# A change to a kernel

A Trainium2 kernel in raw Bass. Each change is traced through the code before it is run; then its result is given, and at the end why.

## The inputs

From the reference program:

~~~python
D_MODEL = 2048
BATCH = 1
SEQ = 256
DEPTH = 2
CHUNK = 64
N_META = 16
N_MIXERS = 2
N_S5_LAYERS = (DEPTH + 1) // 2
N_ATT_LAYERS = DEPTH // 2
EPS = 1e-6
S5_WIDTH = D_MODEL // 2
S5_GROUP = 16
S5_GROUPS = S5_WIDTH // S5_GROUP
S5_STATE = 64
DT_MIN = 1e-3
DT_MAX = 1e-1
HEAD_DIM = 64
N_HEADS = D_MODEL // HEAD_DIM
N_KV = N_HEADS // 8
GQA = N_HEADS // N_KV
Q_WIDTH = N_HEADS * HEAD_DIM
KV_WIDTH = N_KV * HEAD_DIM
WINDOW = 128
WINDOW_CHUNKS = WINDOW // CHUNK
REL_BUCKETS = 32
REL_MAX_DIST = 128
D_FF = 4 * D_MODEL
kernel_name = "hybrid_s5_swa_sink_streaming_trunk"
~~~

The reference program's inputs, by name, type and shape:

~~~text
x: float32 [1, 256, 2048]
meta_tokens: float32 [16, 2048]
norm_mix_gain: float32 [2, 2048]
norm_mlp_gain: float32 [2, 2048]
s5_w_in: float32 [1, 2048, 1024]
s5_log_dt: float32 [1, 64]
s5_a_re: float32 [1, 64, 64]
s5_a_im: float32 [1, 64, 64]
s5_b_re: float32 [1, 64, 64, 16]
s5_b_im: float32 [1, 64, 64, 16]
s5_c_re: float32 [1, 64, 16, 64]
s5_c_im: float32 [1, 64, 16, 64]
s5_d: float32 [1, 1024]
s5_w_glu: float32 [1, 1024, 1024]
s5_b_glu: float32 [1, 1024]
s5_w_out: float32 [1, 1024, 2048]
attn_w_qkv: float32 [1, 2048, 2560]
attn_q_gain: float32 [1, 64]
attn_k_gain: float32 [1, 64]
attn_sinks: float32 [1, 32]
attn_w_o: float32 [1, 2048, 2048]
rel_bias_table: float32 [32, 32]
mlp_w1: float32 [2, 2048, 8192]
mlp_w2: float32 [2, 8192, 2048]
~~~

## The kernel

This version passes the check below. Parts that the changes do not touch are left out, as marked.

~~~python
import math
from contextlib import ExitStack
import numpy as np
import concourse.bass as bass
from concourse import mybir
F32, F32R, I32 = mybir.dt.float32, mybir.dt.float32r, mybir.dt.int32
ACT, ALU, AX = mybir.ActivationFunctionType, mybir.AluOpType, mybir.AxisListType
D, NMETA, SEQ = 2048, 16, 256
L = NMETA + SEQ
KT = D // 128
EPS = 1e-6
WIDTH, GROUPS, GCH, STATE = D // 2, 64, 16, 64
CT = WIDTH // 128
PAIRS = GROUPS // 2
CHUNKS = L // 2
HD, NH, NKV = 64, 32, 4
CHUNK, NC = 64, SEQ // 64
HEADS = NH // NKV
KEYS = 2 * CHUNK + NMETA
RING = 4
N_IN = 16
H_GLU, H_OUT, H_MLP0 = 0, 8, 24
H_QKV = H_MLP0 + 256
H_WO = H_QKV + 40
H_MLP1 = H_WO + 32
H_END = H_MLP1 + 256
G_GLU, G_OUT, G_MLP0 = 0, 2, 6
G_QKV = G_MLP0 + 48
G_WO = G_QKV + 5
# ... lines 30 to 35 stand in the diff
MAGIC = 12582912.0
MAGIC12 = MAGIC / 4096
V_GAIN, V_D, V_BGLU, V_QG, V_KG, NVEC = 0, 64, 72, 80, 81, 82
REL0 = L - 1
NREL = REL0 + CHUNK
NEG = -1.0e30
def shape_constants():
    p = np.arange(128)
    c = np.zeros((128, 6, 128), np.float32)
    c[:, 0] = np.eye(128)
    c[:, 1] = 1.0
    c[:, 2] = (p[:, None] // 64 == p[None] // 64) / 64.0
    c[:, 3] = p[:, None] // 64 == (p[None] // 16) % 2
    c[:, 4] = p[:, None] // 32 == p[None] // 32
    c[:, 5, 0:17] = 8 * np.arange(17)
    c[:, 5, 17:25] = np.arange(8)
    c[:, 5, 32:40] = p[:, None] // 16 == np.arange(8)[None]
    rel = np.arange(NREL) - REL0
    n = np.abs(rel)
    far = np.log(np.maximum(n, 1).astype(np.float32) / np.float32(8)) / np.float32(math.log(16))
    far = np.minimum(8 + (far * np.float32(8)).astype(np.int32), 15)
    bucket = np.where(rel > 0, 16, 0) + np.where(n < 8, n, far)
    onehot = (np.arange(32)[:, None] == bucket[None]).astype(np.float32)
    return c.reshape(128, 768), np.ascontiguousarray(onehot)
def trunk(nc, x, meta, g_mix, g_mlp, w_in, log_dt, a_re, a_im, b_re, b_im, c_re, c_im, d_skip,
          w_glu, b_glu, w_out, w_qkv, q_gain, k_gain, sinks, w_o, rel_table, w1, w2,
          consts, onehot, out):
    ctx = ExitStack()
    sems = {}
    def sem(name):
        if name not in sems:
            sems[name] = ctx.enter_context(nc.semaphore(name))
        return sems[name]
    def sb(name, shape, dt=F32):
        return ctx.enter_context(nc.sbuf_tensor(name, shape, dt))
    def at(offset, name, shape, dt=F32):
        with ExitStack() as st:
            if offset:
                st.enter_context(nc.sbuf_tensor(f"below_{name}", [128, offset // 4], F32))
            return st.enter_context(nc.sbuf_tensor(name, shape, dt))
    BY_CHUNK = [[1, 2], [2, CHUNKS]]
    BOTH = [[0, 2], [1, 4 * CHUNKS]]
    def twice(table, i):
        return view(table[:, 4 * i:4 * i + 4, :], BOTH)
    def by_pair(t):
        if not isinstance(t, bass.AP):
            t = t[:, :, :]
        return t.rearrange("p k (a c) -> p k a c", a=4)
    def view(ap, dims):
        return bass.AP(ap.tensor, ap.offset, [list(ap.ap[0])] + [list(d) for d in dims])
    with ctx:
        h = sb("h", [128, KT, L])
        raw = sb("raw", [128, RING, 2, 512])
        cst = sb("cst", [128, 6, 128])
        vecs = sb("vecs", [128, NVEC])
        hbglu = sb("hbglu", [128, 8])
        sinkb = sb("sinkb", [128, NH])
        var = sb("var", [128, L])
        rs0 = sb("rs0", [128, L])
        rstd = sb("rstd", [128, L])
        acc = ctx.enter_context(nc.psum_tensor("acc", [128, 8, 512], F32))
        ident, ones, block64 = cst[:, 0, :], cst[:, 1, :], cst[:, 2, :]
        mask2, mask32 = cst[:, 3, :], cst[:, 4, :]
        steps, mask8 = cst[:, 5, 0:25], cst[:, 5, 32:40]
        HG, A0, AR, WS = 0, 34816, 52224, 139264
        whi = at(WS, "whi", [128, RING, 2, 512], F32R)
        wlo = at(WS + 16384, "wlo", [128, RING, 2, 512], F32R)
        hg_hi = at(HG, "hg_hi", [128, KT, L], F32R)
        hg_lo = at(HG + 17408, "hg_lo", [128, KT, L], F32R)
        a_hi = at(A0, "a_hi", [128, CT, L], F32R)
        a_lo = at(A0 + 8704, "a_lo", [128, CT, L], F32R)
        rbuf = at(AR, "rbuf", [128, 4, L])
        asq = at(AR + 4352, "asq", [128, 4, L])
        sqb = at(AR + 8704, "sqb", [128, 4, L])
        ssq = at(AR + 13056, "ssq", [128, 4, L])
        hg = at(HG, "hg", [128, KT, L])
        wb = at(HG + 17408, "wb", [128, CT, 2, 2, 128])
        gt = at(HG + 17408, "gt", [128, CT, 2, L], F32R)
        g_hi, g_lo = gt[:, :, 0, :], gt[:, :, 1, :]
        u = at(A0, "u", [128, CT, L])
# ... lines 116 to 124 left out
        tb = at(AR + 29440, "tb", [128, 2, CHUNKS])
# ... lines 126 to 180 left out
        s_raw = [sem(f"raw_landed{k}") for k in range(RING)]
        block = ctx.enter_context(nc.Block())
        def half(h0, i):
            return h0 if i is None else h0 + 32 * i
        def load_half(sp, h0, i, src):
            if h0 >= RING:
                sp.wait_ge(sem("lo_split"), half(h0 - RING + 1, i))
            else:
                sp.wait_ge(sem("in_used"), N_IN - RING + h0 + 1)
            sp.dma_start(raw[:, h0 % RING, :, :], src).then_inc(s_raw[h0 % RING], 16)
        def split_hi(act, h0, i=None):
            k = h0 % RING
            n = 16 * ((N_IN + h0) // RING + 1)
            act.wait_ge(s_raw[k], n if i is None else n + 16 * (32 // RING) * i)
            if h0 >= RING:
                act.wait_ge(sem("half_used"), half(h0 - RING + 1, i))
            nc.scalar.activation(whi[:, k, :, :], raw[:, k, :, :], ACT.Copy).then_inc(sem("hi_split"), 1)
        def split_lo(dve, h0, i=None):
            k = h0 % RING
            dve.wait_ge(sem("hi_split"), half(h0 + 1, i))
            nc.vector.tensor_tensor(wlo[:, k, :, :], raw[:, k, :, :], whi[:, k, :, :],
                                    ALU.subtract).then_inc(sem("lo_split"), 1)
        def mm_half(pe, h0, i, bset, xh, xl, kt, cols, first, last, packed=False):
            pe.wait_ge(sem("lo_split"), half(h0 + 1, i))
            k, n_tok = h0 % RING, cols.stop - cols.start
            for n in range(4):
                for t in range(2):
                    for j, (w, xx) in enumerate(((whi, xh), (whi, xl), (wlo, xh))):
                        o = acc[:, bset + n // 2, SEQ * (n % 2):SEQ * (n % 2 + 1)] if packed \
                            else acc[:, 4 * bset + n, 0:n_tok]
                        m = nc.tensor.matmul(o, w[:, k, t, 128 * n:128 * n + 128], xx[:, kt + t, cols],
                                             start=first and t == 0 and j == 0 and not (packed and n % 2),
                                             stop=last and t == 1 and j == 2, skip_group_check=packed)
            m.then_inc(sem("half_used"), 1)
        ALLT, REAL = slice(0, L), slice(NMETA, L)
        def mm_group(pe, h0, i, g0, gi, xh, xl, halves, cols, ready=None):
            if g0 >= 2:
                pe.wait_ge(sem("group_out"), g0 - 1 if gi is None else g0 - 1 + 6 * gi)
            for j in range(halves):
                if ready:
                    ready(j)
                mm_half(pe, h0 + j, i, g0 % 2, xh, xl, 2 * j, cols, j == 0, j == halves - 1)
# ... lines 223 to 231 left out
                                 ACT.Square).then_inc(sem("sq_ready"), 1)
        def norm_dve(dve, k, g, cols):
            dve.wait_ge(sem("hg_hi_ready"), 4 * (k - 1) + g + 1)
            for t in range(4 * g, 4 * g + 4):
                last = nc.vector.scalar_tensor_tensor(
                    out=gained[k][1][:, t, cols], in0=h[:, t, cols],
                    scalar=vecs[:, V_GAIN + 16 * k + t:V_GAIN + 16 * k + t + 1],
                    in1=gained[k][0][:, t, cols], op0=ALU.mult, op1=ALU.subtract)
            last.then_inc(sem("hg_ready"), 1)
            dve.wait_ge(sem("sq_ready"), 4 * (k - 1) + g + 1)
            nc.vector.tensor_reduce(out=ssq[:, g, cols], in_=sqb[:, :, cols].rearrange("p t n -> p n t"),
                                    axis=AX.X, op=ALU.add).then_inc(sem("ssq_ready"), 1)
        def norm_pe(pe, k, bank, cols):
            n = cols.stop - cols.start
            for g in range(4):
                pe.wait_ge(sem("ssq_ready"), 4 * (k - 1) + g + 1)
                m = nc.tensor.matmul(acc[:, bank, 0:n], ones, ssq[:, g, cols], start=g == 0, stop=g == 3)
            m.then_inc(sem("stat_ready"), 1)
        chain = [0]
        def link(ins):
            chain[0] += 1
            ins.then_inc(sem("dve_chain"), 1)
            nc.vector.wait_ge(sem("dve_chain"), chain[0])
        def newton(y, v, t):
            link(nc.vector.scalar_tensor_tensor(out=t, in0=v, scalar=-0.5, in1=y, op0=ALU.mult, op1=ALU.mult))
            link(nc.vector.tensor_tensor(t, t, y, ALU.mult))
            link(nc.vector.scalar_tensor_tensor(out=y, in0=t, scalar=1.5, in1=y, op0=ALU.add, op1=ALU.mult))
        def norm_rstd_dve(dve, k, cols):
            n = cols.stop - cols.start
            bank = STAT_BANK[k]
            dve.wait_ge(sem("stat_ready"), k + 1)
            nc.vector.tensor_scalar(var[:, cols], acc[:, bank, 0:n], 1.0 / D, EPS, ALU.mult,
                                    ALU.add).then_inc(sem("var_ready"), 1)
            dve.wait_ge(sem("rs0_ready"), k + 1)
            link(nc.vector.tensor_copy(rstd[:, cols], rs0[:, cols]))
            newton(rstd[:, cols], var[:, cols], rs0[:, cols])
        def norm_rstd_act(act, k, cols):
            act.wait_ge(sem("var_ready"), k + 1)
            nc.scalar.activation(rs0[:, cols], var[:, cols], ACT.Ln).then_inc(sem("ln_ready"), 1)
            act.wait_ge(sem("ln_ready"), k + 1)
            nc.scalar.activation(rs0[:, cols], rs0[:, cols], ACT.Exp, scale=-0.5).then_inc(sem("rs0_ready"), 1)
        STAT_BANK = [4, 4 * ((G_MLP0 + 1) % 2), 4 * ((G_QKV + 1) % 2), 4 * ((G_MLP1 + 1) % 2)]
        def mlp_pe(pe, H, G, layer, c, cols):
            h0, g0 = H + 32 * c, G + 6 * c
            atok = slice(0, cols.stop - cols.start)
            k = 1 + 2 * layer
            for g in range(2):
                def ready(j):
                    if c == 0 and g == 0 and j % 2 == 0:
                        pe.wait_ge(sem("hg_ready"), 4 * (k - 1) + j // 2 + 1)
                    if c == 0 and g == 0 and j == 6:
                        pe.wait_ge(sem("group_out"), g0)
                        norm_pe(pe, k, STAT_BANK[k], cols)
                if c == 0 and g == 1:
                    pe.wait_ge(sem("var_ready"), k + 1)
                mm_group(pe, h0 + 8 * g, None, g0 + g, None, *gained[k], 8, cols, ready)
            for g in range(4):
                def ready(j):
                    if g == 0 and j % 2 == 0:
                        pe.wait_ge(sem("a_ready"), 16 * layer + 2 * c + j // 2 + 1)
                mm_group(pe, h0 + 16 + 4 * g, None, g0 + 2 + g, None, a_hi, a_lo, 4, atok, ready)
        def mm_wide(pe, h0, bset, kt, first, last):
            pe.wait_ge(sem("lo_split"), h0 + 1)
            k = h0 % RING
            for n in range(4):
                for t in range(2):
                    cols = slice(128 * n, 128 * n + 128)
                    nc.tensor.matmul(acc[:, 4 * bset + n, :], whi[:, k, t, cols], hg3[:, :, kt + t, REAL],
                                     start=first and t == 0, stop=False, skip_group_check=True)
                    m = nc.tensor.matmul(acc[:, 4 * bset + n, 0:SEQ], wlo[:, k, t, cols], hg3_hi[:, kt + t, REAL],
                                         start=False, stop=last and t == 1, skip_group_check=True)
            m.then_inc(sem("half_used"), 1)
        def mlp1_pe(pe, c):
            h0, g0 = H_MLP1 + 32 * c, G_MLP1 + 6 * c
            for g in range(2):
                def ready(j):
                    if c == 0 and g == 0 and j % 2 == 0:
                        pe.wait_ge(sem("hg_ready"), 8 + j // 2 + 1)
                    if c == 0 and g == 0 and j == 6:
                        pe.wait_ge(sem("group_out"), g0)
# ... lines 312 to 343 stand in the diff
            k = 1 + 2 * layer
            def a_count(m):
                return 16 * layer + 2 * c + m if i is None else 16 * layer + m + 2 * i
            def low(g):
                dve.wait_ge(sem("a_hi_ready"), a_count(g + 1))
# ... lines 349 to 355 stand in the diff
                    dve.wait_ge(sem("half_used"), half(h0 + j + 1, i))
                    src = acc[:, 4 * ((g0 + ends) % 2):4 * ((g0 + ends) % 2) + 4, 0:n]
                    if ends < 2:
                        if layer or ends or i is not None or c:
                            dve.wait_ge(sem("a_sq_ready"), a_count(ends))
                        if layer:
                            dve.wait_ge(sem("low_part"), a_count(ends) - 15)
                            nc.vector.tensor_tensor(rbuf[:, :, 0:n], rbuf[:, :, 0:n], src,
                                                    ALU.add).then_inc(sem("both_parts"), 1)
                            dve.wait_ge(sem("both_parts"), a_count(ends) - 15)
                            src = rbuf[:, :, 0:n]
                        nc.vector.scalar_tensor_tensor(
                            out=rbuf[:, :, 0:n], in0=src, scalar=0.0,
                            in1=view(rstd[:, cols], [[0, 4], [1, n]]),
                            op0=ALU.max, op1=ALU.mult).then_inc(sem("group_out"), 1)
                    else:
# ... lines 372 to 378 stand in the diff
                        if layer and i is None and c == 0:
                            nc.vector.tensor_copy(dst, src).then_inc(sem("group_out"), 1)
                        else:
                            nc.vector.tensor_tensor(dst, dst, src, ALU.add).then_inc(sem("group_out"), 1)
                if h0 + j + RING < H_END:
                    split_lo(dve, h0 + j + RING, i)
                if ends in (0, 1):
                    low(ends)
                if last_chunk and ends is not None and ends >= 2 and layer == 0:
                    norm_dve(dve, 2, ends - 2, ALLT)
        def bias_load(eng, k):
            bd = bias_dram
            if k < 2:
                eng.dma_start(bias_w[64 * k:64 * k + 64, :, :],
                              bass.AP(bd.tensor, REL0 - 2 * CHUNK + 1,
                                      [[1, 64], [NREL, NH], [1, 128]])).then_inc(sem("bias_landed"), 16)
            else:
                pr, par = (k - 2) // 2, k % 2
                first = REL0 - NMETA - CHUNK * (2 * pr + par + 1) + 1
                eng.dma_start(bias_m[64 * par:64 * par + 64, pr, :, :],
                              bass.AP(bd.tensor, first, [[1, 64], [NREL, NH], [1, NMETA]])).then_inc(sem("bias_landed"), 16)
        def mlp_act(act, H, G, layer, c, i, cols, last_chunk):
# ... lines 401 to 407 stand in the diff
                    split_hi(act, h0 + j + RING, i)
                if layer == 0 and c == 0 and i is None and j in BIAS_AFTER:
                    if j == BIAS_AFTER[0]:
                        act.wait_ge(sem("bias_stored"), 16)
                        act.wait_ge(sem("g_ready"), CT)
                    bias_load(act, BIAS_AFTER.index(j))
                if ends in (0, 1):
                    cnt = 16 * layer + ends + (2 * c if i is None else 2 * i)
                    if layer:
                        low = 4 * ((g0 + ends) % 2)
                        act.wait_ge(sem("half_used"), half(h0 + j + 1, i))
                        act.wait_ge(sem("a_sq_ready"), cnt)
                        nc.scalar.activation(rbuf[:, :, 0:n], acc[:, low:low + 4, n:2 * n],
                                             ACT.Copy).then_inc(sem("low_part"), 1)
                    act.wait_ge(sem("group_out"), g0 + ends + 1 if i is None else g0 + ends + 1 + 6 * i)
                    if layer or c or ends or i is not None:
                        act.wait_ge(sem("a_ready"), cnt)
                    nc.scalar.activation(asq[:, :, 0:n], rbuf[:, :, 0:n], ACT.Square).then_inc(sem("a_sq_ready"), 1)
                    act.wait_ge(sem("a_sq_ready"), cnt + 1)
                    nc.scalar.activation(a_hi[:, 4 * ends:4 * ends + 4, 0:n], asq[:, :, 0:n],
                                         ACT.Copy).then_inc(sem("a_hi_ready"), 1)
                if last_chunk and ends is not None and ends >= 2 and layer == 0:
                    norm_act(act, 2, ends - 2, ALLT, (sem("group_out"), g0 + ends + 1))
        SIN_FULL = 6.283185
        (ARE, AIM, LDT, DT, LRE, LIM, MAG, F1, SH, SN, BRE, NBIM, BIM, FRE, NFIM, FIM, AR2, NAI2, AI2, MAGT, FH, FL,
         T0, T1, T2, T3, T4) = range(27)
        ANGLE_PART = [slice(0, 8), slice(8, PAIRS)]
        def P(k):
            return prm[:, k, :]
        def raw_in(k):
            return raw[:, k, :, :].rearrange("p t (a n) -> p (t a) n", a=2)
        @block.sync
        def _(sp):
            for b in range(4):
                for tb in range(2):
                    sp.dma_start(xs[:, tb, 512 * b:512 * b + 512],
                                 x[0, 128 * tb:128 * tb + 128, 512 * b:512 * b + 512]).then_inc(sem(f"x_landed{b}"), 16)
                if b == 0:
                    sp.dma_start(ms[:, :], meta).then_inc(sem("ms_landed"), 16)
            for part, b in enumerate((b_re, b_im)):
                sp.dma_start(braw[:, part, :], b[0].rearrange("(q g) p c -> q (g p c)", g=2)).then_inc(sem("b_landed"), 16)
            for g in range(4):
                for j in range(4):
                    k = 4 * g + j
                    if k >= RING:
                        sp.wait_ge(sem("in_used"), k - RING + 1)
                    src = w_in[0][512 * j:512 * j + 512, 256 * g:256 * g + 256]
                    sp.dma_start(raw_in(k % RING), src.rearrange("(t p) n -> p t n", p=128)).then_inc(s_raw[k % RING], 16)
            def stream(h0, w, n_groups, halves, col0=0):
                for g in range(n_groups):
                    for j in range(halves):
                        src = w[256 * j:256 * j + 256, col0 + 512 * g:col0 + 512 * g + 512]
                        load_half(sp, h0 + halves * g + j, None, src.rearrange("(t p) n -> p t n", p=128))
            def stream_mlp(H, layer):
                with sp.Fori(0, 8) as c:
                    for g in range(2):
# ... lines 464 to 473 stand in the diff
            stream(H_QKV, w_qkv[0], 1, 8, D)
            stream(H_QKV + 8, w_qkv[0], 4, 8)
            for k, (g, j) in enumerate(WO_ORDER):
                src = w_o[0, 256 * j:256 * j + 256, 512 * g:512 * g + 512]
                load_half(sp, H_WO + k, None, src.rearrange("(t p) n -> p t n", p=128))
            stream_mlp(H_MLP1, 1)
            for g in range(4):
                sp.wait_ge(sem("group_out"), G_MLP1 + 44 + g + 1)
                sp.dma_start(out[0].rearrange("(b p) n -> p b n", p=128)[:, :, 512 * g:512 * g + 512],
                             out_rows[:, :, 512 * g:512 * g + 512]).then_inc(sem("out_landed"), 16)
            sp.wait_ge(sem("out_landed"), 4 * 16)
        @block.tensor
        def _(pe):
            tr = nc.tensor.transpose
            pe.wait_ge(sem("cst_landed"), 16)
            pe.wait_ge(sem("gain_landed"), 16)
            tr(acc[:, 5, 0:KT], vrow[0:KT, :], ident[0:KT, 0:KT]).then_inc(sem("gain_tr"), 1)
            pe.wait_ge(sem("dt_spread"), 1)
            for k in range(3):
                m = tr(acc[:, 4, PAIRS * k:PAIRS * (k + 1)], prow[:, k, :], ident[0:PAIRS, 0:PAIRS])
            m.then_inc(sem("par_tr"), 1)
            def x_unit(n):
                if n == 0:
                    pe.wait_ge(sem("ms_landed"), 16)
                if n % 2 == 0:
                    pe.wait_ge(sem(f"x_landed{n // 2}"), 32)
                if n >= 2:
                    pe.wait_ge(sem("x_out"), n - 1)
                for t in range(2):
                    k, bank = 2 * n + t, 2 * (n % 2) + t
                    tr(acc[:, bank, 0:NMETA], ms[:, 128 * k:128 * k + 128], ident[0:NMETA, 0:NMETA])
                    for tb in range(2):
                        m = tr(acc[:, bank, NMETA + 128 * tb:NMETA + 128 * tb + 128],
                               xs[:, tb, 128 * k:128 * k + 128], ident)
                m.then_inc(sem("x_tr"), 1)
            for n in range(6):
                x_unit(n)
            pe.wait_ge(sem("b_landed"), 32)
            pe.wait_ge(sem("par_out"), 1)
            for part in range(2):
                if part:
                    pe.wait_ge(sem("gain_out"), 1)
                for c in range(GCH):
                    m = tr(acc[:, 4 + part, PAIRS * c:PAIRS * (c + 1)], braw[:, part, c::GCH],
                           ident[0:PAIRS, 0:PAIRS])
                m.then_inc(sem("b_tr"), 1)
            x_unit(6)
            x_unit(7)
            for part in range(2):
                pe.wait_ge(sem(f"c_landed{part}"), 16 * 8)
                pe.wait_ge(sem("bt_out"), part + 1)
                for t in range(4):
                    m = tr(acc[:, 4 + part, 128 * t:128 * t + 128], craw[:, part, t, :], ident)
                m.then_inc(sem("c_tr"), 1)
            IN_BANK = [6, 0, 6, 6]
            def in_half(g, j):
                k = 4 * g + j
                if g == 0:
                    pe.wait_ge(sem("hg0_ready"), 2 * j + 2)
                if g == 1 and j == 0:
                    pe.wait_ge(sem("x_out"), 8)
                if g >= 2 and j == 0:
                    pe.wait_ge(sem("u_out"), 1 if g == 2 else 3)
                pe.wait_ge(s_raw[k % RING], 16 * (k // RING + 1))
                for n in range(2):
                    for t in range(4):
                        m = nc.tensor.matmul(acc[:, IN_BANK[g] + n, 0:L], raw_in(k % RING)[:, t, 128 * n:128 * n + 128],
                                             hg[:, 4 * j + t, :], start=j == 0 and t == 0, stop=j == 3 and t == 3)
                m.then_inc(sem("in_used"), 1)
            in_half(0, 0)
            in_half(0, 1)
            pe.wait_ge(sem("dssq_ready"), 1)
            pe.wait_ge(sem("cc_out"), 1)
            for tb in range(2):
                nc.tensor.matmul(acc[:, 4, NMETA + 128 * tb:NMETA + 128 * tb + 128], ones, dssq[:, tb, :],
                                 start=True, stop=True, skip_group_check=True)
            nc.tensor.matmul(acc[:, 4, 0:NMETA], ones[0:NMETA, :], dssq[0:NMETA, 2, 0:NMETA], start=True, stop=True,
                             skip_group_check=True).then_inc(sem("stat_ready"), 1)
            in_half(0, 2)
            in_half(0, 3)
# ... lines 554 to 580 left out
            def responses():
                pe.wait_ge(sem("wb_ready"), 4)
                pe.wait_ge(sem("dg_ready"), 1)
                for power in range(2):
                    for i in range(CT):
                        o = acc[:, 4 + power, 64 * i:64 * i + 64]
                        if power == 0:
                            nc.tensor.matmul(o, ident, dg[:, i, :], start=i == 0, stop=False, skip_group_check=True)
                        for part in range(2):
                            m = nc.tensor.matmul(o, bp[:, power, part, 128 * i:128 * i + 128],
                                                 cc[:, part, 4 * i:4 * i + 4, :],
                                                 start=power == 1 and part == 0 and i == 0, stop=part == 1,
                                                 skip_group_check=True)
                m.then_inc(sem("kd_tr"), 1)
            def s5_in(i):
# ... lines 596 to 600 left out
                for part in range(2):
                    for r in range(2):
                        for a in range(4):
                            rows = slice(32 * a, 32 * a + 32)
                            m = nc.tensor.matmul(acc[:, a, CHUNKS * part:CHUNKS * (part + 1)],
                                                 wb[rows, i, 1 - r, part, :], u[rows, i, r::2],
                                                 start=part == 0 and r == 0, stop=r == 1,
                                                 skip_group_check=True)
                m.then_inc(sem("v_ready"), 1)
            def s5_out(i):
                bank = 4 + i % 2
# ... lines 612 to 615 left out
                for r, power, s in ((0, 0, 0), (1, 1, 0), (1, 0, 1)):
                    nc.tensor.matmul(acc[:, bank, CHUNKS * r:CHUNKS * (r + 1)], kd[:, power, i, :],
                                     u[:, i, s::2], start=r == 0, stop=False, skip_group_check=True)
# ... lines 619 to 622 left out
                for r in range(2):
                    for part, zz, k in ((0, zc, 0), (1, zc, 1), (1, zs, 0), (0, zs, 1)):
                        for a in range(4):
                            m = nc.tensor.matmul(
                                acc[32 * a:32 * a + 32, bank, CHUNKS * r + 1:CHUNKS * (r + 1)],
                                ca[:, r, part, i, 32 * a:32 * a + 32], zz[i % 2][:, k, CHUNKS * a:CHUNKS * (a + 1) - 1],
                                start=False, stop=zz is zs and k == 1, skip_group_check=True)
# ... lines 630 to 648 left out
            for g in range(4):
# ... lines 650 to 652 left out
                mm_group(pe, H_OUT + 4 * g, None, G_OUT + g, None, a_hi, a_lo, 4, ALLT, ready)
            for c in range(8):
                mlp_pe(pe, H_MLP0, G_MLP0, 0, c, ALLT)
            def kv_stats():
                pe.wait_ge(sem("group_out"), G_QKV + 1)
# ... lines 658 to 666 left out
            def q_stat(n):
# ... lines 668 to 670 left out
                for pr in range(2):
                    for t in range(4):
                        m = nc.tensor.matmul(acc[:, 7, 8 * pr + 2 * t:8 * pr + 2 * t + 2],
                                             qsq[:, t, 128 * pr:128 * pr + 128], block64[:, 0::64],
                                             start=True, stop=True, skip_group_check=True)
                m.then_inc(sem("q_stat"), 1)
            def scores(s):
# ... lines 678 to 682 left out
                for t in range(4):
                    nc.tensor.matmul(acc[:, 6, 32 * t:32 * t + 32], qn[:, t, 128 * pr:128 * pr + 128],
                                     kk[:, n, :, 0:NMETA], start=True, stop=True, skip_group_check=True)
                for t in range(4):
                    for cp in range(2):
                        c = 2 * pr + cp
                        m = nc.tensor.matmul(acc[64 * cp:64 * cp + 64, 4 + t // 2, 256 * (t % 2):256 * (t % 2) + 256],
                                             qn[:, t, CHUNK * c:CHUNK * c + CHUNK],
                                             kk[:, n, :, NMETA + CHUNK * c:NMETA + CHUNK * c + 128],
                                             start=True, stop=True, skip_group_check=True)
# ... lines 693 to 704 left out
            def values(s):
# ... lines 706 to 709 left out
                for par in range(2):
                    rows = slice(64 * par, 64 * par + 64)
                    for cp in range(2):
                        o = acc[rows, 7, :].rearrange("p (t c q) -> p t c q", t=4, c=2)[:, :, cp, :]
                        nc.tensor.matmul(o, vw[:, 2 * pr + cp, n, :],
                                         ptw[:, par::2, CHUNK * cp:CHUNK * cp + CHUNK],
                                         start=cp == 0, stop=False, skip_group_check=True)
                    for t in range(4):
                        m = nc.tensor.matmul(acc[rows, 7, 128 * t:128 * t + 128], vm[:, n, 2 * t + par, :],
                                             ptm[:, :], start=False, stop=True, skip_group_check=True)
# ... lines 720 to 734 left out
            for g in range(5):
# ... lines 736 to 739 left out
                if g >= 1:
                    pe.wait_ge(sem("group_out"), G_QKV + g)
                if g == 2:
                    pe.wait_ge(sem("kv_read"), 1)
                def ready(j):
                    if g == 0 and j % 2 == 0:
                        pe.wait_ge(sem("hg_ready"), 4 + j // 2 + 1)
                    if g == 0 and j == 6:
                        pe.wait_ge(sem("group_out"), G_QKV)
# ... lines 749 to 760 left out
            for k, (g, j) in enumerate(WO_ORDER):
                if j == 0:
                    if g == 0:
                        pe.wait_ge(sem("group_out"), G_WO)
                    if g == 1:
                        pe.wait_ge(sem("s_read"), 8)
                    if g == 2:
                        pe.wait_ge(sem("group_out"), G_WO + 1)
                if g == 0 and j % 2 == 0:
                    pe.wait_ge(sem("o_ready"), j // 2 + 1)
                mm_half(pe, H_WO + k, None, WO_BANK[g], o_hi, o_lo, 2 * j, slice(0, SEQ), j == 0, j == 7, True)
# ... lines 772 to 776 left out
        def _(act):
# ... lines 778 to 793 left out
            def turns(src, dst_half, dst_full, ready, done):
                act.wait_ge(sem(ready), 1)
                nc.scalar.activation(dst_full, src, ACT.Sin, scale=SIN_FULL)
                nc.scalar.activation(dst_half, src, ACT.Sin, scale=SIN_FULL / 2).then_inc(sem(done), 1)
            def spread(dst, src, ready, n, done):
                act.wait_ge(sem(ready), n)
                for part in range(2):
                    for g in range(2):
                        ps = slice(64 * g, 64 * g + 64)
                        op = nc.scalar.activation(dst[ps, part, :].rearrange("p (q g c) -> p q g c", g=2, c=GCH)[:, :, g, :],
                                                  src[ps, part, :, :], ACT.Copy)
# ... lines 805 to 866 left out
            for i in range(CT):
                act.wait_ge(sem("y_ready"), i + 1)
                nc.scalar.activation(tb[:, :, :], y_of(i), ACT.Square, scale=math.sqrt(0.044715)).then_inc(sem("ysq_ready"), 1)
                act.wait_ge(sem("t_made"), i + 1)
                nc.scalar.activation(thb[:, :, :], tb[:, :, :], ACT.Tanh, scale=math.sqrt(2 / math.pi)).then_inc(sem("th_ready"), 1)
# ... lines 872 to 878 left out
            for j in range(8):
                split_hi(act, H_GLU + j + RING)
                if j % 4 == 3:
                    g = j // 4
                    act.wait_ge(sem("half_used"), H_GLU + j + 1)
# ... lines 884 to 889 left out
                    act.wait_ge(sem("group_out"), G_GLU + g + 1)
                    nc.scalar.activation(a_hi[:, 4 * g:4 * g + 4, :], rbuf[:, :, :], ACT.Copy,
                                         scale=0.5).then_inc(sem("z_hi_ready"), 1)
            for j in range(16):
                split_hi(act, H_OUT + j + RING)
                if j % 4 == 3:
                    norm_act(act, 1, j // 4, ALLT, (sem("group_out"), G_OUT + j // 4 + 1))
# ... lines 897 to 905 left out
            def q_squares(n):
                act.wait_ge(sem("group_out"), G_QKV + 2 + n)
# ... lines 908 to 931 left out
            def out_hi(n):
                act.wait_ge(sem("o_out"), 2 * n + 2)
                if n == 0:
                    act.wait_ge(sem("half_used"), H_WO)
# ... lines 936 to 948 left out
            for j in range(40):
# ... lines 950 to 955 left out
                split_hi(act, H_QKV + j + RING)
                g = j // 8
                if j == 7:
                    act.wait_ge(sem("group_out"), G_QKV + 1)
# ... lines 960 to 969 left out
            for j in range(32):
                split_hi(act, H_WO + j + RING)
# ... lines 972 to 976 left out
                if j in WO_ENDS:
                    norm_act(act, 3, WO_ENDS[j], REAL, (sem("group_out"), G_WO + WO_ENDS[j] + 1))
# ... lines 979 to 983 left out
        def _(pool):
# ... lines 985 to 990 left out
            rows = [(V_GAIN + 16 * k, (g_mix, g_mlp)[k % 2][k // 2].rearrange("(a b) -> a b", b=128)) for k in (1, 2, 3)]
            rows += [(V_D, d_skip[0].rearrange("(a b) -> a b", b=128)),
                     (V_BGLU, b_glu[0].rearrange("(a b) -> a b", b=128))]
            for part, c in enumerate((c_re, c_im)):
                for t in range(4):
                    for g in range(2):
                        src = c[0].rearrange("(t q g) c p -> t g q c p", t=4, g=2)[t, g]
                        pool.dma_start(craw[:, part, t, 64 * g:64 * g + 64], src).then_inc(sem(f"c_landed{part}"), 16)
            for r0, src in rows:
                pool.dma_start(vrow[r0:r0 + src.shape[0], :], src).then_inc(sem("vec_landed"), 16)
# ... lines 1001 to 1005 left out
            pool.dma_start(sinkb[:, :], bass.AP(sinks.tensor, sinks.offset, [[0, 128], [1, NH]])).then_inc(sem("sink_landed"), 16)
# ... lines 1007 to 1044 left out
        def _(dve):
# ... lines 1046 to 1053 left out
            def exp_exact(dst, src):
                x_, k_, r_, q_ = P(T0), P(T1), P(T2), P(T3)
                link(ts(x_, src, -87.0, 88.0, ALU.max, ALU.min))
# ... lines 1057 to 1068 left out
            def to_nearest(dst, src, magic=MAGIC):
                link(ts(dst, src, magic, magic, ALU.add, ALU.subtract))
# ... lines 1071 to 1119 left out
            def scale(dst, src, re, im, sign, done):
# ... lines 1121 to 1123 left out
                tt(dst[:, :, :, :], src[:, :, :, :], f_re, ALU.mult)
                link(tt(btmp[:, :, :, :], src[:, ::-1, :, :], f_im, ALU.mult))
# ... lines 1126 to 1213 left out
            def s5_cubic(i):
                dve.wait_ge(sem("ysq_ready"), i + 1)
                stt(out=tb[:, :, :], in0=tb[:, :, :], scalar=1.0, in1=y_of(i), op0=ALU.add,
# ... lines 1217 to 1249 left out
            for j in range(8):
                split_lo(dve, H_GLU + j + RING)
                if j % 4 == 3:
# ... lines 1253 to 1258 left out
                    stt(out=rbuf[:, :, :], in0=rbuf[:, :, :], scalar=1.0, in1=asq[:, :, :],
                        op0=ALU.add, op1=ALU.mult).then_inc(sem("group_out"), 1)
                    dve.wait_ge(sem("z_hi_ready"), g + 1)
                    stt(out=a_lo[:, 4 * g:4 * g + 4, :], in0=rbuf[:, :, :], scalar=0.5,
                        in1=a_hi[:, 4 * g:4 * g + 4, :], op0=ALU.mult, op1=ALU.subtract).then_inc(sem("z_ready"), 1)
            def residual(G, g, cols):
                n = cols.stop - cols.start
                dst = h[:, 4 * g:4 * g + 4, cols]
                tt(dst, dst, acc[:, 4 * ((G + g) % 2):4 * ((G + g) % 2) + 4, 0:n], ALU.add).then_inc(sem("group_out"), 1)
            for j in range(16):
                if j % 4 == 3:
                    dve.wait_ge(sem("half_used"), H_OUT + j + 1)
                    residual(G_OUT, j // 4, ALLT)
                split_lo(dve, H_OUT + j + RING)
# ... lines 1273 to 1319 left out
            def out_low(n):
                dve.wait_ge(sem("o_hi_ready"), n + 1)
                rows = (slice(None), slice(4 * n, 4 * n + 4))
                tt(o_lo[rows], o_sb[rows], o_hi[rows], ALU.subtract).then_inc(sem("o_ready"), 1)
# ... lines 1324 to 1335 left out
            for j in range(40):
# ... lines 1337 to 1339 left out
                if j % 8 == 7:
                    dve.wait_ge(sem("half_used"), H_QKV + j + 1)
                    b = 4 * ((G_QKV + g) % 2)
                    if g == 0:
                        tt(kvb[:, :, :], acc[:, b:b + 4, 0:L], view(rstd[:, :], [[0, 4], [1, L]]),
                           ALU.mult).then_inc(sem("group_out"), 1)
                        dve.wait_ge(sem("group_out"), G_QKV + 1)
# ... lines 1347 to 1351 left out
                    else:
                        if g > 1:
                            dve.wait_ge(sem("s_ready"), 2 * g - 2)
                        tt(qn[:, :, :].rearrange("p t (c q) -> p (t c) q", q=CHUNK)[:, :, ::-1],
                           acc[:, 0:2, :].rearrange("p b (c q) -> p (b c) q", q=CHUNK),
                           view(rstd[:, REAL], [[0, 4], [1, SEQ]]), ALU.mult).then_inc(sem("group_out"), 1)
                    if g == 4:
                        out_low(0)
                split_lo(dve, H_QKV + j + RING)
# ... lines 1361 to 1369 left out
                if j == 10:
                    dve.wait_ge(sem("k_root"), 1)
                    newton(ky[:, :, :], kv_[:, :, :], ksq[:, :, :])
                    for n in range(NKV):
                        ps = slice(64 * (n % 2), 64 * (n % 2) + 64)
                        for dst, src in ((slice(0, NMETA), slice(0, NMETA)), (slice(NMETA + CHUNK, None), slice(NMETA, L))):
                            op = stt(out=kk[ps, n, n % 2, dst], in0=kvb[ps, n // 2, src], scalar=vecs[ps, V_KG:V_KG + 1],
                                     in1=ky[ps, n // 2, src], op0=ALU.mult, op1=ALU.mult)
# ... lines 1378 to 1382 left out
            for j in range(32):
                if j in WO_ENDS:
                    g = WO_ENDS[j]
                    dve.wait_ge(sem("half_used"), H_WO + j + 1)
                    dst = h[:, 4 * g:4 * g + 4, REAL]
                    tt(dst, dst, acc[:, WO_BANK[g]:WO_BANK[g] + 2, :].rearrange("p b (t n) -> p (b t) n", t=2),
                       ALU.add).then_inc(sem("group_out"), 1)
                split_lo(dve, H_WO + j + RING)
# ... lines 1391 to 1417 left out
~~~

## The check

Each version is built for the chip and then run in the instruction-level simulator with its race detector on. The run must end, and the outputs must be finite and agree with the reference within bounds. A version can fail by a data race, a semaphore race, a deadlock, NaN or inf, wrong values, a read of memory that it has not written, or a refusal by the build. The simulator fills memory that was never written with NaN and refuses most reads of bytes that still belong to an earlier tile. The race detector takes semaphore waits and drains, with what follows from them, as order. Queue order serves between TensorE's matmuls and transposes, except in the row-tile case below; on another engine it does not order a compute instruction's write after an earlier compute instruction's read, whatever the distance. It also counts as data races, when nothing orders them, two engines on one PSUM bank and 32-partition quadrant, reads included; two matmuls from different row tiles of one tiling mode into one bank and quadrant; and two Pool instructions in which different Q7 cores both read or both write the same 16 partitions, the cores being counted from each operand's start partition. A wait on an engine's compute instruction covers its earlier compute instructions. Most reads of SBUF or PSUM bytes last written under another tensor's name are refused, padding included.

## Change 1, to the kernel above

~~~diff
--- before.py
+++ after.py
@@ -30,6 +30,9 @@
 G_MLP1 = G_WO + 4
 WO_ORDER = [(g, j) for g in (0, 1) for j in range(6)] + [(g, j) for g in (0, 1) for j in (6, 7)] \
     + [(g, j) for g in (2, 3) for j in range(8)]
+W2_ORDER = [(0, 0), (0, 1), (1, 0), (1, 1), (0, 2), (0, 3), (1, 2), (1, 3)] + [(g, j) for g in (2, 3) for j in range(4)]
+ENDS = ({7: 0, 15: 1, 19: 2, 23: 3, 27: 4, 31: 5},
+        {7: 0, 15: 1, **{16 + k: 2 + g for k, (g, j) in enumerate(W2_ORDER) if j == 3}})
 WO_ENDS = {WO_ORDER.index((g, 7)): g for g in range(4)}
 WO_BANK = [0, 4, 0, 2]
 BIAS_AFTER = (9, 12, 17, 20, 24, 28)
@@ -312,32 +315,32 @@
                         norm_pe(pe, 3, STAT_BANK[3], REAL)
                 if c == 0 and g == 1:
                     pe.wait_ge(sem("var_ready"), 4)
-                pe.wait_ge(sem("group_out"), g0 + g - 1)
+                pe.wait_ge(sem("group_out"), g0 + (g if c else g - 1))
                 for j in range(8):
                     ready(j)
                     mm_wide(pe, h0 + 8 * g + j, (g0 + g) % 2, 2 * j, j == 0, j == 7)
-            for g in range(4):
-                bank = 4 * ((g0 + 2 + g) % 2)
-                pe.wait_ge(sem("group_out"), g0 + 1 + g)
-                if c == 0:
+            for kk_, (g, j) in enumerate(W2_ORDER):
+                bank = 2 * g
+                if j == 0:
+                    pe.wait_ge(sem("group_out"), g0 + 1 + g // 2)
+                if j == 0 and c == 0:
                     for tb in range(2):
                         for t in range(4):
                             nc.tensor.matmul(acc[:, bank + tb, 128 * t:128 * t + 128],
                                              h[:, 4 * g + t, NMETA + 128 * tb:NMETA + 128 * tb + 128], ident,
                                              start=t == 0, stop=False, skip_group_check=True)
-                for j in range(4):
-                    if g == 0 and j % 2 == 0:
-                        pe.wait_ge(sem("a_ready"), 16 + 2 * c + j // 2 + 1)
-                    pe.wait_ge(sem("lo_split"), h0 + 16 + 4 * g + j + 1)
-                    k = (h0 + 16 + 4 * g + j) % RING
-                    for t in range(2):
-                        for tb in range(2):
-                            rows = slice(128 * tb, 128 * tb + 128)
-                            for n, (xx, w) in enumerate(((a_hi, whi), (a_lo, whi), (a_hi, wlo))):
-                                m = nc.tensor.matmul(acc[:, bank + tb, :], xx[:, 2 * j + t, rows], w[:, k, t, :],
-                                                     start=c > 0 and j == 0 and t == 0 and n == 0,
-                                                     stop=j == 3 and t == 1 and n == 2, skip_group_check=True)
-                    m.then_inc(sem("half_used"), 1)
+                if g == 0 and j % 2 == 0:
+                    pe.wait_ge(sem("a_ready"), 16 + 2 * c + j // 2 + 1)
+                pe.wait_ge(sem("lo_split"), h0 + 16 + kk_ + 1)
+                k = (h0 + 16 + kk_) % RING
+                for t in range(2):
+                    for tb in range(2):
+                        rows = slice(128 * tb, 128 * tb + 128)
+                        for n, (xx, w) in enumerate(((a_hi, whi), (a_lo, whi), (a_hi, wlo))):
+                            m = nc.tensor.matmul(acc[:, bank + tb, :], xx[:, 2 * j + t, rows], w[:, k, t, :],
+                                                 start=c > 0 and j == 0 and t == 0 and n == 0,
+                                                 stop=j == 3 and t == 1 and n == 2, skip_group_check=True)
+                m.then_inc(sem("half_used"), 1)
         def mlp_dve(dve, H, G, layer, c, i, cols, last_chunk):
             h0, g0 = (H + 32 * c, G + 6 * c) if i is None else (H, G)
             n = cols.stop - cols.start
@@ -349,7 +352,7 @@
                 nc.vector.tensor_tensor(a_lo[:, 4 * g:4 * g + 4, 0:n], asq[:, :, 0:n],
                                         a_hi[:, 4 * g:4 * g + 4, 0:n], ALU.subtract).then_inc(sem("a_ready"), 1)
             for j in range(32):
-                ends = {7: 0, 15: 1, 19: 2, 23: 3, 27: 4, 31: 5}.get(j)
+                ends = ENDS[layer].get(j)
                 if ends is not None:
                     if ends == 0 and i is None and c == 0:
                         norm_rstd_dve(dve, k, cols)
@@ -372,7 +375,7 @@
                         g = ends - 2
                         dve.wait_ge(sem("group_out"), g0 + ends - 5 if i is None else g0 + ends - 5 + 6 * i)
                         if layer:
-                            src = acc[:, 4 * ((g0 + ends) % 2):4 * ((g0 + ends) % 2) + 2, :]
+                            src = acc[:, 2 * g:2 * g + 2, :]
                             dst = out_rows[:, :, 512 * g:512 * g + 512]
                         else:
                             dst = h[:, 4 * g:4 * g + 4, cols]
@@ -401,7 +404,7 @@
             h0, g0 = (H + 32 * c, G + 6 * c) if i is None else (H, G)
             n = cols.stop - cols.start
             for j in range(32):
-                ends = {7: 0, 15: 1, 19: 2, 23: 3, 27: 4, 31: 5}.get(j)
+                ends = ENDS[layer].get(j)
                 if ends == 0 and i is None and c == 0:
                     norm_rstd_act(act, 1 + 2 * layer, cols)
                 if h0 + j + RING < H_END:
@@ -464,10 +467,9 @@
                         for j in range(8):
                             src = w1[layer, 256 * j:256 * j + 256, bass.ds(c * 1024 + 512 * g, 512)]
                             load_half(sp, H + 8 * g + j, c, src.rearrange("(t p) n -> p t n", p=128))
-                    for g in range(4):
-                        for j in range(4):
-                            src = w2[layer, bass.ds(c * 1024 + 256 * j, 256), 512 * g:512 * g + 512]
-                            load_half(sp, H + 16 + 4 * g + j, c, src.rearrange("(t p) n -> p t n", p=128))
+                    for k, (g, j) in enumerate(W2_ORDER if layer else [(g, j) for g in range(4) for j in range(4)]):
+                        src = w2[layer, bass.ds(c * 1024 + 256 * j, 256), 512 * g:512 * g + 512]
+                        load_half(sp, H + 16 + k, c, src.rearrange("(t p) n -> p t n", p=128))
             stream(H_GLU, w_glu[0], 2, 4)
             stream(H_OUT, w_out[0], 4, 4)
             stream_mlp(H_MLP0, 0)
~~~

### Trace

1. The hunks in order.
   - Constants: adds W2_ORDER (16 entries, g 0 and 1 interleaved) and ENDS, one table per layer.
   - mlp1_pe, w1 part: the group_out wait goes from `g0 + g - 1` to `g0 + (g if c else g - 1)`.
   - mlp1_pe, w2 part: the loop follows W2_ORDER. The bank goes from `4 * ((g0 + 2 + g) % 2)` to `2 * g`. The group_out wait goes from `g0 + 1 + g` to `g0 + 1 + g // 2`, at j == 0 only. The lo_split count and ring slot use kk_.
   - mlp_dve: `ends` comes from ENDS[layer], and the layer-1 source becomes `acc[:, 2 * g:2 * g + 2, :]`.
   - mlp_act: `ends` comes from ENDS[layer].
   - stream_mlp: w2 tiles are loaded in W2_ORDER for layer 1, plain order for layer 0.

2. Tables. In W2_ORDER the positions with j == 3 are (0,3) at 5, (1,3) at 7, (2,3) at 11, (3,3) at 15. ENDS[1] is therefore {7:0, 15:1, 21:2, 23:3, 27:4, 31:5}. ENDS[0] equals the old dict, so layer 0 keeps its behaviour. The order of ends 0 to 5 is still increasing, so group_out counts still map to groups g0 to g0+5.

3. Loads. Does the SP load the tile that PE consumes at each half? SP loads `w2[... c*1024 + 256*j ..., 512*g ...]` into half H+16+k for k, (g, j) in W2_ORDER. PE at kk_ reads slot (h0+16+kk_) % RING and uses `xx[:, 2 * j + t, rows]`. The pairing holds for every k. For layer 0 the list comprehension gives (0,0), (0,1), ... as before; its g and j are local to the comprehension, and the outer loop rebinds both afterwards.

4. Group numbers. G_MLP0 = 6, G_QKV = 54, G_WO = 59, and `G_MLP1 = G_WO + 4` = 63. So g0 = 63 + 6c: 63 at c=0, 69 at c=1, 105 at c=7, odd for every c. In w1, `mm_wide(..., (g0 + g) % 2, ...)` with `acc[:, 4 * bset + n, :]` puts g=0 in bset 1, banks 4 to 7, and g=1 in bset 0, banks 0 to 3. The old w2 banks agree with that parity: g=0 had bank 4 behind group_out 64, once w1 group 0 had left.

5. w1 wait. At c=0, g=0 it is 62 as before, with banks 4 to 7. WO groups use banks 0, 4, 0, 2 onward; the one in banks 4 and 5 is g=1, out at 61. At c=0, g=1 the wait is 63, so WO has all gone. At c=1, g=0 the wait is 69, so every w2 group of chunk 0 has been evacuated, including g=3 in banks 6 and 7. At c=1, g=1 the wait is 70. No bank of the previous chunk is overwritten early.

6. w2 g=0: which banks, and who last used them? `bank = 2 * g` = 0, so banks 0 and 1, and g=1 takes banks 2 and 3. By step 4 those four banks hold w1 group 1 of this same chunk. Its readers are these.
   - DVE at j=15, ends=1: `src = acc[:, 4 * ((g0 + ends) % 2):...+4, 0:n]` is banks 0 to 3, (63+1) % 2 = 0, read by the `tensor_tensor` that adds it to rbuf.
   - ACT at j=15, ends=1: `low = 4 * ((g0 + ends) % 2)` = 0, reading `acc[:, low:low + 4, n:2 * n]` with Copy into rbuf.
   Only after both, at the later `group_out` increment, does the count reach g0+2 = 65.

7. Does the PE wait for 65 before writing banks 0 and 1? At kk_=0, (g, j) = (0, 0), it executes `pe.wait_ge(sem("group_out"), g0 + 1 + g // 2)` = 64. That count is reached when w1 group 0 (banks 4 to 7) has been scaled on DVE. It says nothing of w1 group 1.

8. Could another wait supply the missing order? At c=0 the very next instructions are the identity matmuls into `acc[:, bank + tb, ...]`, start=True at t == 0, with nothing between them and the group_out wait. They sit behind the last `mm_wide` of w1 group 1 in queue order only, and that matmul's half_used increment is what lets DVE and ACT begin their reads. So no wait stands between the PE writes and those reads.

9. For c > 0 the remaining waits before the first write are `a_ready >= 16 + 2c + 1` and `lo_split >= h0 + 17`. The a_ready count comes from low(0), called in DVE's j=7 iteration. The lo_split count comes from `split_lo(dve, h0 + j + RING, i)` at j=12, as 12+4 = 16. Both precede DVE's j=15 iteration, so neither covers the reads. The halves for kk_=1 and kk_=2 need DVE j=13 and 14, also too early. Only kk_=3, half h0+19, is split in iteration j=15 after the ends block.

10. Consequence. After w1's sixteenth half, PE proceeds straight to bank 0. At the same time DVE waits `half_used >= h0 + 16`, then low_part; ACT waits the same half_used and reads. PE writes and ACT/DVE reads of banks 0 to 3 are unordered, same bytes and same quadrants. The Trainium skill's PSUM page says that a TensorE write with a reader on the same bank and quadrant raises PSUM_COLLISION, with no arbitration. The values would suffer too: with start=True the bank's sums are overwritten before ReLU sees them.

11. w2 g=2 and g=3: banks 4 to 7, wait g0+2 = 65. These banks held w1 group 0, out at 64. That part is ordered.

12. DVE sources for w2: ends=2..5 gives g=0..3 and `acc[:, 2 * g:2 * g + 2, :]`, the banks PE wrote. At j=21 it waits half_used h0+22, that is kk_=5 = (0,3). At j=23 it is kk_=7 = (1,3). Both match, and the shape stays [128, 2, 512].

13. Deadlock? DVE at j=15 needs half_used h0+16, from w1 alone. PE at kk_=4, (0,2), needs a_ready 16+2c+2, from low(1) in the same DVE iteration, after its ends block. PE at (2,0) needs group_out g0+2, also from there. Next chunk's w1 needs g0+6, from DVE j=31, which needs half_used h0+32 already issued by PE. No cycle appears.

14. Accumulation flags under interleaving: g=0 and g=1 are open together but in banks 0, 1 and 2, 3, so a start in bank 2 clears no bit of bank 0. At c=0 the preload's t == 0 start clears each bank once. New operands are of the same kinds as before. Nothing in the diff is a build matter.

15. Weighing. The wait of 64 is one short for banks 0 to 3, which w1 group 1 still occupies because g0 is odd. It is met first at c=0 with the identity matmuls, and on every schedule the accesses lack an order. Wrong values would follow from the same fault, but the detector should meet the race at those accesses first. The forecast is a data race on PSUM between TensorE and ScalarE or VectorE.

Verdict before the run: it fails with a data race (chance of passing: 3 in 100).

### Result

The version failed with a data race.

~~~text
PsumBankConflict: PSUM bank conflict (core 0): Activation READ(acc) and the earlier PE WRITE(acc) both use PSUM bank 0, partitions 0-31, and nothing orders them: the earlier instruction is PE instruction #9740 and engine Activation is only synchronized with PE instructions through #9729.
Prior Instruction I-11235 :  PE Matmult out=[dt.float32@acc_set:[[4096, 128], [1, 512]]] in=[dt.float32r@wlo_set:[[4096, 128], [1, 512]], dt.float32r@a_hi_set:[[2176, 128], [1, 128]]] start_tensor_calc=False stop_tensor_calc=False tile_size=(128, 128) tile_position=(0, 0) 
Current Instruction I-16129 : ACT Activation wait:S[a_sq_ready]>=17 out=[dt.float32@rbuf_set:[[1088, 128], [272, 4], [1, 256]]] in=[dt.float32@acc_set+256:[[4096, 128], [512, 4], [1, 256]], 0, 1, 0] func=ActivationFunctionType.Copy  update:S[low_part]++1
~~~

## Trying a fix

Steps 6, 7 and 10 hold: a_sq_ready>=17 marks ACT's c=0, ends=1 read in bank 0; PE's a_hi/wlo matmul (#9740) lacks order past #9729. The count 64 frees banks 4 to 7; placing g 0 and 1 there keeps the early start.

~~~diff
--- before.py
+++ after.py
@@ -321,5 +321,5 @@
                     mm_wide(pe, h0 + 8 * g + j, (g0 + g) % 2, 2 * j, j == 0, j == 7)
             for kk_, (g, j) in enumerate(W2_ORDER):
-                bank = 2 * g
+                bank = 2 * ((g + 2) % 4)
                 if j == 0:
                     pe.wait_ge(sem("group_out"), g0 + 1 + g // 2)
@@ -376,5 +376,6 @@
                         dve.wait_ge(sem("group_out"), g0 + ends - 5 if i is None else g0 + ends - 5 + 6 * i)
                         if layer:
-                            src = acc[:, 2 * g:2 * g + 2, :]
+                            bank = 2 * ((g + 2) % 4)
+                            src = acc[:, bank:bank + 2, :]
                             dst = out_rows[:, :, 512 * g:512 * g + 512]
                         else:
~~~

Groups 0 and 1 now use banks 4 to 7 after g0 + 1, and groups 2 and 3 use banks 0 to 3 after g0 + 2, so each write follows the evacuation. DVE reads the same mapping. For c > 0, w1 waits for g0 and g0 + 1, which also covers the moved banks. Counts and ring slots stay unchanged, and no wait cycle appears. The remaining risk is a hidden dependence in left-out lines on out_rows or the old order. Chance of passing: 93 in 100.

The patched version passed the check.

The pass shows that the conflict is gone and that no second fault stood behind it in the check; the patched version was not run on a chip. The patch cures the fault and keeps the early start of groups 0 and 1. For c > 0 the change's wait `g0 + (g if c else g - 1)` now orders more than the banks need: g0 - 2, then g0, would do.

## Why change 1 failed

The deciding rule, two engines on one bank and quadrant with nothing ordering them, comes from the message and the check.

Before the change `bank = 4 * ((g0 + 2 + g) % 2)` and the wait `g0 + 1 + g` moved together. The second product entered banks 0 and 1 with its group 1, behind 65.

A chip would be harmed: the Trainium skill's PSUM page reports `PSUM_COLLISION` and wrong reads, and a write landing first destroys the sums.

The trace in hindsight. The forecast was right. Steps 6 and 7 decided it, and steps 8 and 9 then closed the other waits.

Step 15 is right that the identity matmuls are the first unordered writes. If its "at those accesses first" means those matmuls, the message does not bear that out: it names a product of `wlo` and `a_hi`, likely the third after the eight identity matmuls. The chunk, the bank and the unordered reader are as traced.

The result settles that ACT's read is one of the unordered reads. The DVE read of the same banks was not reported. The patched version shows that the count of 64 is enough once groups 0 and 1 sit in the banks it releases.

To carry over. When a change moves accumulation groups to other PSUM banks, recompute for each new bank which earlier group last held it, and check that some wait ahead of the PE's first write there can pass only after all that group's reads, on ACT as well as DVE.
